# A change to a kernel

A Trainium2 kernel in Tile. Each change is traced through the code before it is run; then its result is given, and at the end why.

## The inputs

From the reference program:

~~~python
D_MODEL = 1024
BATCH = 1
SEQ = 512
DEPTH = 1
CTX_LEN = 256
GRID_W = 64
A_HEADS = 4
A_DK = 128
A_DV = 128
A_KW = A_HEADS * A_DK
A_VW = A_HEADS * A_DV
A_CHUNK = 64
B_WIDTH = 512
HYENA_ORDER = 2
HYENA_SHORT = 3
HYENA_EMB = 33
HYENA_BANDS = (HYENA_EMB - 1) // 2
HYENA_FFN = 64
HYENA_FAST_DECAY = 0.3
HYENA_SLOW_DECAY = 1.5
HYENA_TARGET = 1e-2
HYENA_SHIFT = 0.05
HYENA_L1_EPS = 1e-6
D_FF = 2816
N_MOD = 9
RMS_EPS = 1e-6
COL_V = 0
COL_FFW = COL_V + A_VW
COL_FBW = COL_FFW + A_KW
COL_Q = COL_FBW + A_KW
COL_G = COL_Q + A_KW
COL_HY = COL_G + A_VW
COL_MERGE = COL_HY + 3 * B_WIDTH
IN_COLS = COL_MERGE + 2 * D_MODEL
kernel_name = 'hgrn2_hyena_macaron_dit_layer'
_drawn_inputs = setup_inputs
def setup_inputs(seed: int = 0) -> dict:
    key = jax.random.key(seed)
    ks = jax.random.split(key, 32)
    nrm = jax.random.normal
    f32 = jnp.float32
    d = D_MODEL
    return {
        'x': nrm(ks[0], (BATCH, SEQ, d), f32),
        'c': nrm(ks[1], (BATCH, d), f32),
        'ctx': nrm(ks[2], (BATCH, CTX_LEN, d), f32),
        'c_ctx': nrm(ks[3], (d,), f32),
        'mod_w': nrm(ks[4], (DEPTH, d, N_MOD * d), f32) * d ** -0.5,
        'mod_b': nrm(ks[5], (DEPTH, N_MOD * d), f32) * 0.01,
        'ffn_w_gate': nrm(ks[6], (DEPTH, 2, d, D_FF), f32) * d ** -0.5,
        'ffn_w_up': nrm(ks[7], (DEPTH, 2, d, D_FF), f32) * d ** -0.5,
        'ffn_w_down': nrm(ks[8], (DEPTH, 2, D_FF, d), f32) * D_FF ** -0.5,
        'w_in': nrm(ks[9], (DEPTH, d, IN_COLS), f32) * d ** -0.5,
        'hgrn_lb_logits': nrm(ks[10], (DEPTH + 1, 2, A_KW), f32) * 0.1,
        'hgrn_norm_w': 1.0 + 0.1 * nrm(ks[11], (DEPTH, A_DV), f32),
        'hyena_conv_w': nrm(ks[12], (DEPTH, HYENA_SHORT, 3 * B_WIDTH), f32) * HYENA_SHORT ** -0.5,
        'hyena_conv_b': nrm(ks[13], (DEPTH, 3 * B_WIDTH), f32) * 0.01,
        'hyena_w1': nrm(ks[14], (DEPTH, HYENA_EMB, HYENA_FFN), f32) * HYENA_EMB ** -0.5,
        'hyena_b1': nrm(ks[15], (DEPTH, HYENA_FFN), f32) * 0.1,
        'hyena_freq1': 1.0 + 0.1 * nrm(ks[16], (DEPTH, HYENA_FFN), f32),
        'hyena_w2': nrm(ks[17], (DEPTH, HYENA_FFN, HYENA_FFN), f32) * HYENA_FFN ** -0.5,
        'hyena_b2': nrm(ks[18], (DEPTH, HYENA_FFN), f32) * 0.1,
        'hyena_freq2': 1.0 + 0.1 * nrm(ks[19], (DEPTH, HYENA_FFN), f32),
        'hyena_w3': nrm(ks[20], (DEPTH, HYENA_FFN, HYENA_ORDER * 2 * B_WIDTH), f32) * HYENA_FFN ** -0.5,
        'hyena_bias': nrm(ks[21], (DEPTH, HYENA_ORDER, B_WIDTH), f32),
        'w_proj_a': nrm(ks[22], (DEPTH, A_VW, d), f32) * A_VW ** -0.5,
        'w_proj_b': nrm(ks[23], (DEPTH, B_WIDTH, d), f32) * B_WIDTH ** -0.5,
        'w_out': nrm(ks[24], (DEPTH, d, d), f32) * d ** -0.5,
        'final_norm_w': 1.0 + 0.1 * nrm(ks[25], (d,), f32),
    }
def setup_inputs(seed=0):
    import zlib
    import numpy as np
    out = dict(_drawn_inputs(seed))
    spreads = {}
    factors = {'ctx': 26.515,
     'c_ctx': 8.0,
     'mod_b': 3.46,
     'hgrn_lb_logits': 21.868,
     'hgrn_norm_w': 2.971,
     'hyena_conv_b': 8.0,
     'hyena_freq1': 6.401,
     'hyena_freq2': 29.19}
    for name, (base, spread) in spreads.items():
        noise = np.random.default_rng([zlib.crc32(name.encode()), seed]).standard_normal(out[name].shape)
        drawn = base * np.exp(spread * noise) if base else spread * noise
        out[name] = __import__('jax').numpy.asarray(drawn.astype(out[name].dtype))
    for name, factor in factors.items():
        out[name] = (out[name] * factor).astype(out[name].dtype)
    return out
~~~

## The kernel

This version passes the check below. Parts that the changes do not touch are left out, as marked.

~~~python
import math
from contextlib import ExitStack
import numpy as np
import concourse.bass as bass
import concourse.tile as tile
from concourse import mybir
from concourse._compat import with_exitstack
F32 = mybir.dt.float32
F32R = mybir.dt.float32r
BF16 = mybir.dt.bfloat16
U8 = mybir.dt.uint8
AF = mybir.ActivationFunctionType
ALU = mybir.AluOpType
PSUM = bass.MemoryType.PSUM
DRAM = bass.MemoryType.DRAM
P = 128
L = 512
C = 256
T = L + C
D = 1024
KT = D // P
FT = 22
NH = 4
GROUPS = ((0, 8), (8, 15), (15, 22))
EPS = 1e-6
GRID_W = 64
EMB = 33
TWO_PI_A = 6.28125
TWO_PI_B = 2.0 * math.pi - 6.28125
MAGIC = 12582912.0
PI_IN = 3.1415925
MT_FFW, MT_FBW, MT_Q, MT_G, MT_HY, MT_MA, MT_MB = 4, 8, 12, 16, 20, 32, 40
S_MODB, S_LB, S_NW, S_CW, S_CB, S_FNW = 0, 72, 88, 89, 125, 137
S_COLS = 145
class Clock:
    def __init__(self):
        self.pe = 0.0
        self.vec = 0.0
    def step(self, cost):
        pe, vec = cost
        self.pe += pe
        if vec:
            self.vec = max(self.vec, self.pe) + vec
    def fill(self, filler):
        c = next(filler, None)
        if c is None:
            return False
        self.pe += c[0]
        self.vec = max(self.vec, self.pe - c[0]) + c[1]
        return True
    def run(self, chains, filler, start, width=1, slack=0.6):
        todo, live = list(enumerate(chains)), []
# ... lines 53 to 66 left out
def layer_kernel(ctx: ExitStack, tc: tile.TileContext, a: dict, out: bass.AP):
    nc = tc.nc
    V, A, G, PE = nc.vector, nc.scalar, nc.gpsimd, nc.tensor
    const = ctx.enter_context(tc.tile_pool(name="const", bufs=1))
    wp = ctx.enter_context(tc.tile_pool(name="wp", bufs=1))
    mx = ctx.enter_context(tc.tile_pool(name="mx", bufs=1))
    psp = ctx.enter_context(tc.tile_pool(name="psp", bufs=1, space=PSUM))
    dr = ctx.enter_context(tc.tile_pool(name="dr", bufs=1, space=DRAM))
    def ps(name):
        return psp.tile([P, 512], F32, tag="ps", name=name, bufs=8)
    def c8(name, dims, dt=F32):
        return mx.tile([P] + dims, dt, tag="c8", name=name, bufs=8)
    def c4(name, dims, dt=F32):
        return mx.tile([P] + dims, dt, tag="c4", name=name, bufs=8)
    def c2(name, dims, dt=F32):
        return mx.tile([P] + dims, dt, tag="c2", name=name, bufs=15)
    def c1(name, dims, dt=F32):
        return mx.tile([P] + dims, dt, tag="c1", name=name, bufs=8)
    def load(dst, src):
        nc.sync.dma_start(out=dst, in_=src)
    def store(dst, src):
        nc.sync.dma_start(out=dst, in_=src)
    def split(hi, lo, x):
        A.copy(hi, x)
        V.tensor_tensor(out=lo, in0=x, in1=hi.bitcast(F32), op=ALU.subtract)
    def raw_tile(name):
        return wp.tile([P, 1024], F32, tag="wraw", name=name, bufs=3)
    RING, ONE8, TWO4 = range(3)
    hold = lambda x, kinds: [y + (k,) for y, k in zip(x, kinds)]
    plan = []
    for g, (f0, f1) in enumerate(GROUPS):
        plan += [(a[w][0, ft], 1024) for ft in range(f0, f1) for w in ("wg", "wu")]
        down = [(a["wd"][0, dm, :, f0 * P:f1 * P], (f1 - f0) * P) for dm in range(KT)]
        plan += hold(down, [ONE8] * 3 + [RING] * 5) + down[3:6] if g == len(GROUPS) - 1 else down
    plan += [None] * 52
    plan += [(a["w_pa"][i], 1024) for i in range(4)]
    plan += hold([(a["w_out"][dm], 1024) for dm in range(KT)], [ONE8] * 2 + [TWO4] * 4 + [RING] * 2)
    for g, (f0, f1) in enumerate(GROUPS):
        gu = [(a[w][1, ft], 1024) for ft in range(f0, f1) for w in ("wg", "wu")]
# ... lines 106 to 116 left out
    def allowed(f):
        if f[0] == "z":
            return f[1] == 0 or (state["conv"] and f[1] - state["heads"] < 3)
        if f[0] == "pb":
            return ("z", 3, 1) in state["done"] and state["heads"] > 1
        return True
# ... lines 123 to 138 left out
    def prefetch(ahead=2):
        while wstate["next"] < len(plan) and len(wstate["held"]) < ahead:
            src, cols, *kind = plan[wstate["next"]] or choose()
            wstate["next"] += 1
            raw = raw_tile("wraw")
            load(raw[:, :cols], src)
            if kind == [ONE8]:
                both = c8("wkeep", [2, 1024], F32R)
                hi, lo = both[:, 0], both[:, 1]
            elif kind == [TWO4]:
                hi, lo = (c4("wkeep", [1024], F32R) for _ in range(2))
            else:
                hi = wp.tile([P, 1024], F32R, tag="whi", name="whi", bufs=3)
                lo = wp.tile([P, 1024], F32R, tag="wlo", name="wlo", bufs=3)
            split(hi[:, :cols], lo[:, :cols], raw[:, :cols])
            wstate["held"].append((hi, lo))
    def weights(ahead=2):
        prefetch(max(ahead, 1))
        return wstate["held"].pop(0)
    def mm3(outs, whi, wlo, xs, first, last):
        for o, (xhi, xlo) in zip(outs, xs):
            PE.matmul(o, whi, xhi, start=first, stop=False)
            PE.matmul(o, whi, xlo, start=False, stop=False)
        for o, (xhi, xlo) in zip(outs, xs):
            PE.matmul(o, wlo, xhi, start=False, stop=last)
    sm = const.tile([P, S_COLS], F32, name="sm")
    load(sm, a["smalls"])
    cT = const.tile([P, KT, 2], F32, name="cT")
    load(cT, a["cT"])
    cvr = mx.tile([1, 2 * D], F32, tag="c8", name="cvr", bufs=8)
    load(cvr, a["cvec"])
    pe_r = const.tile([P, 4, 8], F32, name="pe_r")
    load(pe_r, a["pos_r"])
    pe_c = c1("pe_c", [4, 64])
    load(pe_c, a["pos_c"])
    ident = const.tile([P, P], F32, name="ident")
    load(ident, a["ident"])
    ones = const.tile([P, P], F32, name="ones")
    V.memset(ones, 1.0)
    eps_t = const.tile([P, 1], F32, name="eps_t")
    V.memset(eps_t, EPS)
    m_lat = const.tile([P, 72], F32, name="m_lat")
    m_ctx = const.tile([P, 40], F32, name="m_ctx")
    h2s = const.tile([64, 516], F32, name="h2s")
    sm64 = const.tile([64, 68], F32, name="sm64")
    masks = const.tile([P, 7, P], U8, name="masks")
    nhi = const.tile([P, KT, L], F32R, name="nhi")
    nlo = const.tile([P, KT, L], F32R, name="nlo")
    h_dram = dr.tile([P, KT, L], F32, name="h_dram")
    k_dram = dr.tile([2, 2, 2, P, 4 * 256], F32, name="k_dram")
    x1_dram = dr.tile([4, P, 512], F32, name="x1_dram")
    x2_dram = dr.tile([4, P, L], F32, name="x2_dram")
    th_dram = dr.tile([16, P, L], F32, name="th_dram")
    oa_dram = dr.tile([NH, P, L], F32, name="oa_dram")
    sg_dram = dr.tile([NH, P, L], F32, name="sg_dram")
    hl = [c8("hl", [4, L]) for _ in range(2)]
    hc = c8("hc", [KT, C])
    for i in range(2):
        load(hl[i], a["xT"][:, 4 * i:4 * i + 4])
    load(hc, a["ctxT"])
    lbt = const.tile([P, 6, 8], F32, name="lbt")
    l0, l1 = sm[:, S_LB:S_LB + 8], sm[:, S_LB + 8:S_LB + 16]
    V.tensor_tensor(out=lbt[:, 0], in0=l0, in1=l1, op=ALU.max)
    V.tensor_tensor(out=lbt[:, 1], in0=l0, in1=lbt[:, 0], op=ALU.subtract)
    V.tensor_tensor(out=lbt[:, 2], in0=l1, in1=lbt[:, 0], op=ALU.subtract)
    A.activation(lbt[:, 1:3], lbt[:, 1:3], AF.Exp)
    V.tensor_tensor(out=lbt[:, 3], in0=lbt[:, 1], in1=lbt[:, 2], op=ALU.add)
    V.reciprocal(out=lbt[:, 3], in_=lbt[:, 3])
    V.tensor_tensor(out=lbt[:, 0], in0=lbt[:, 1], in1=lbt[:, 3], op=ALU.mult)
    V.tensor_scalar(out=lbt[:, 4], in0=lbt[:, 0], scalar1=-0.5, scalar2=0.5, op0=ALU.mult, op1=ALU.add)
    V.tensor_scalar(out=lbt[:, 5], in0=lbt[:, 0], scalar1=0.5, scalar2=0.5, op0=ALU.mult, op1=ALU.add)
    lb_c1, lb_c0 = lbt[:, 4], lbt[:, 5]
    lb_n1 = const.tile([P, 8], F32, name="lb_n1")
    V.tensor_scalar_mul(out=lb_n1, in0=lb_c1, scalar1=-1.0)
    A.activation(cT, cT, AF.Silu)
    cvb = c8("cvb", [2, D])
    for i in range(4):
        p_ = ps("ps_cv")
        PE.matmul(p_, ones[0:1, :], cvr[:, i * 512:i * 512 + 512], start=True, stop=True)
        A.activation(cvb[:, i // 2, (i % 2) * 512:(i % 2) * 512 + 512], p_, AF.Silu)
    junk = c8("junk", [2048])
    def mod_tile(j, dm, both, alloc=None):
        raw = alloc("wmod", [1024]) if alloc else raw_tile("wmod")
        load(raw, a["mod_w"][j * 8 + dm])
        col = j * 8 + dm
        for i, m in enumerate((m_lat, m_ctx) if both else (m_lat,)):
            V.scalar_tensor_tensor(out=junk[:, 0:1024], in0=raw, scalar=1.0, in1=cvb[:, i], op0=ALU.mult, op1=ALU.mult,
                                   accum_out=m[:, col:col + 1])
    def mod_fin(j, both):
        cs = slice(j * 8, j * 8 + 8)
        for m in (m_lat, m_ctx) if both else (m_lat,):
            V.tensor_tensor(out=m[:, cs], in0=m[:, cs], in1=sm[:, S_MODB + j * 8:S_MODB + j * 8 + 8], op=ALU.add)
            if j in (1, 4, 7):
                V.tensor_scalar_add(out=m[:, cs], in0=m[:, cs], scalar1=1.0)
            if j in (2, 5, 8):
                V.tensor_scalar_mul(out=m[:, cs], in0=m[:, cs], scalar1=0.5)
    def mod_steps():
        for j in range(2, 9):
            for dm in range(8):
                mod_tile(j, dm, j < 5)
                if dm == 7:
                    mod_fin(j, j < 5)
                yield
    def hk(hs, kt):
        return hs[kt // 4][:, kt % 4] if isinstance(hs, list) else hs[:, kt]
    def sq_add(acc, x, kt, alloc, n, eng=None):
        if kt == 0:
            A.activation(acc, x, AF.Square)
            return
        t = alloc("sq", [n])
        A.activation(t, x, AF.Square)
        if eng is G:
            G.tensor_tensor(out=acc, in0=acc, in1=t, op=ALU.add)
        else:
            V.tensor_tensor(out=acc, in0=acc, in1=t, op=ALU.add)
    def rstd_steps(acc, n, name, res):
        k = n // P
        p_ = ps("ps_sum")
        for c in range(k):
            PE.matmul(p_[:, c:c + 1], acc[:, c * P:c * P + P], ones[:, 0:1], start=True, stop=True)
        rr = const.tile([P, 4], F32, tag="rr", name="rr", bufs=2)
        A.activation(rr[:, 0:k], p_[:, 0:k], AF.Sqrt, bias=eps_t, scale=1.0 / D)
        V.reciprocal(out=rr[:, 0:k], in_=rr[:, 0:k])
        dg = c2("dg", [4, P])
        for c in range(k):
            V.tensor_scalar_mul(out=dg[:, c], in0=ident, scalar1=rr[:, c:c + 1])
        yield
        pr = ps("ps_rb")
        for c in range(k):
            PE.matmul(pr[:, c * P:c * P + P], ones, dg[:, c], start=True, stop=True)
        r = (c2 if n > 256 else c1)(name, [n])
        A.copy(r, pr[:, 0:n])
        res.append(r)
        yield
    def modulate(hs, r, s, ohi, olo, m, js, jm, alloc, on_pool=False):
        n = s.stop - s.start
        for kt in range(KT):
            cs = m[:, jm * 8 + kt:jm * 8 + kt + 1]
            ch = m[:, js * 8 + kt:js * 8 + kt + 1]
            t = alloc("mt", [n])
            if on_pool:
                G.tensor_tensor(out=t, in0=hk(hs, kt)[:, s], in1=r, op=ALU.mult)
                A.activation(t, t, AF.Identity, bias=ch, scale=cs)
                A.copy(ohi[:, kt, s], t)
                G.tensor_tensor(out=olo[:, kt, s], in0=t, in1=ohi[:, kt, s].bitcast(F32), op=ALU.subtract)
            else:
                V.scalar_tensor_tensor(out=t, in0=hk(hs, kt)[:, s], scalar=cs, in1=r, op0=ALU.mult, op1=ALU.mult)
                A.activation(ohi[:, kt, s], t, AF.Identity, bias=ch)
                V.scalar_tensor_tensor(out=olo[:, kt, s], in0=t, scalar=ch, in1=ohi[:, kt, s].bitcast(F32),
                                       op0=ALU.add, op1=ALU.subtract)
            yield
    def norm_steps(acc, hs, s, ohi, olo, m, js, jm, alloc, on_pool=False):
        res = []
        yield from rstd_steps(acc, s.stop - s.start, "r", res)
        yield from modulate(hs, res[0], s, ohi, olo, m, js, jm, alloc, on_pool)
    def adv(gen, n=1):
        for _ in range(n):
            next(gen, None)
    LS, CS_ = slice(0, L), slice(0, C)
    def gate_up(ws, xs, pss):
        whi, wlo = ws
        for kt in range(KT):
            ks = slice(kt * P, kt * P + P)
            mm3(pss, whi[:, ks], wlo[:, ks], [(hi[:, kt, s], lo[:, kt, s]) for hi, lo, s in xs], kt == 0, kt == KT - 1)
    def hidden(pg, pu, n, alloc, alloc2):
        sg = alloc("sg", [n])
        md = alloc("md", [n])
        mid = alloc2("mid", [2, n], F32R)
        A.activation(sg, pg, AF.Silu)
        V.tensor_tensor(out=md, in0=pu, in1=sg, op=ALU.mult)
        split(mid[:, 0], mid[:, 1], md)
        return mid
    def down(ws, mids, outs):
        whi, wlo = ws
        nf = len(mids)
        for i in range(nf):
            ks = slice(i * P, i * P + P)
            mm3(outs, whi[:, ks], wlo[:, ks], mids[i], i == 0, i == nf - 1)
    def residual(hs, dm, s, p_, m, jg):
        x = hk(hs, dm)[:, s]
        V.scalar_tensor_tensor(out=x, in0=p_, scalar=m[:, jg * 8 + dm:jg * 8 + dm + 1], in1=x, op0=ALU.mult, op1=ALU.add)
    chi = c8("chi", [KT, C], F32R)
    clo = c8("clo", [KT, C], F32R)
    acc = c2("acc", [L])
    accc = c1("accc", [C])
    for kt in range(KT):
        v3 = hk(hl, kt).rearrange("p (r w) -> p r w", w=GRID_W)
        if kt < 4:
            e = pe_r[:, kt, :].unsqueeze(2).broadcast_to([P, 8, GRID_W])
        else:
            e = pe_c[:, kt - 4, :].unsqueeze(1).broadcast_to([P, 8, GRID_W])
        V.tensor_tensor(out=v3, in0=v3, in1=e, op=ALU.add)
        sq_add(acc, hk(hl, kt), kt, c2, L, G)
    for kt in range(KT):
        sq_add(accc, hc[:, kt], kt, c1, C, G)
    rl, rx = [], []
    stats = [rstd_steps(acc, L, "r", rl), rstd_steps(accc, C, "rc", rx)]
    pm1 = [ps("ps_m1") for _ in range(2)]
    for i in range(8):
        mod_tile(0, i, True, c4)
        raw = c4("wmod1", [1024])
        load(raw, a["mod_w1"][i])
        for q in range(2):
            PE.matmul(pm1[q][0:2, :], cT[:, i], raw[:, q * 512:q * 512 + 512], start=i == 0, stop=i == 7)
        if i >= 6:
            adv(stats[0])
            adv(stats[1])
    mrow = mx.tile([2, D], F32, tag="c8", name="mrow", bufs=8)
    for q in range(2):
        A.copy(mrow[:, q * 512:q * 512 + 512], pm1[q][0:2, :])
    prefetch()
    p_ = ps("ps_mt")
    for dm in range(8):
        PE.matmul(p_[:, 2 * dm:2 * dm + 2], mrow[:, dm * P:dm * P + P], ident[0:2, 0:2], start=True, stop=True)
    pv = p_[:, 0:16].rearrange("p (d i) -> p d i", i=2)
    V.tensor_copy(m_lat[:, 8:16], pv[:, :, 0])
    V.tensor_copy(m_ctx[:, 8:16], pv[:, :, 1])
    mod_fin(1, True)
    mod_fin(0, True)
    g1 = modulate(hl, rl[0], LS, nhi, nlo, m_lat, 0, 1, c2)
    g2 = modulate(hc, rx[0], CS_, chi, clo, m_ctx, 0, 1, c1, True)
    for _ in range(KT):
        adv(g1)
        adv(g2)
    def filter_net():
        mf = raw_tile("mf")
        load(mf[:, 0:896], a["masks"])
        V.tensor_copy(masks.rearrange("p l s -> p (l s)"), mf[:, 0:896])
        load(sm64, a["smalls64"])
        zw = raw_tile("zw")
        load(zw[0:EMB, 0:512], a["zT"])
        load(zw[0:EMB, 512:576], a["hy_w1"])
        yield
        def sine_layer(dst, p_, b, fr):
            u, kk = junk[0:64, 1024:1536], junk[0:64, 1536:2048]
            V.tensor_scalar(out=u, in0=p_[:64, :], scalar1=b, scalar2=fr, op0=ALU.add, op1=ALU.mult)
            V.tensor_scalar(out=kk, in0=u, scalar1=1.0 / (2.0 * math.pi), scalar2=MAGIC, op0=ALU.mult, op1=ALU.add)
            V.tensor_scalar_sub(out=kk, in0=kk, scalar1=MAGIC)
            V.scalar_tensor_tensor(out=u, in0=kk, scalar=-TWO_PI_A, in1=u, op0=ALU.mult, op1=ALU.add)
            V.scalar_tensor_tensor(out=u, in0=kk, scalar=-TWO_PI_B, in1=u, op0=ALU.mult, op1=ALU.add)
            V.tensor_scalar(out=u, in0=u, scalar1=PI_IN, scalar2=-PI_IN, op0=ALU.min, op1=ALU.max)
            A.activation(dst, u, AF.Sin)
        p1 = ps("ps_f1")
        PE.matmul(p1[:64, :], zw[0:EMB, 512:576], zw[0:EMB, 0:512], start=True, stop=True)
        h1 = raw_tile("h1")[0:64, 0:512]
        sine_layer(h1, p1, sm64[:, 64:65], sm64[:, 65:66])
        yield
        p2 = ps("ps_f2")
        PE.matmul(p2[:64, :], sm64[:, 0:64], h1, start=True, stop=True)
        V.memset(h2s[:, 0:1], 0.0)
        sine_layer(h2s[:, 1:513], p2, sm64[:, 66:67], sm64[:, 67:68])
        yield
    def background():
        mods = mod_steps()
        for _ in filter_net():
            yield
            adv(mods)
            yield
            adv(mods)
            yield
        yield from mods
    bg = background()
    lat_x, ctx_x = (nhi, nlo, LS), (chi, clo, CS_)
    for gi, (f0, f1) in enumerate(GROUPS):
        ml, mc = [], []
        for ft in range(f0, f1):
            pss = []
            for _ in range(2):
                pl, pc = ps("ps_gl"), ps("ps_gc")
                gate_up(weights(), [lat_x, ctx_x], [pl, pc[:, 0:C]])
                pss.append((pl, pc[:, 0:C]))
            ml.append(hidden(pss[0][0], pss[1][0], L, c2, c4))
            mc.append(hidden(pss[0][1], pss[1][1], C, c1, c2))
            adv(bg, 1 if ft < 3 else 3)
        lx = [[(x[:, 0], x[:, 1])] for x in ml]
        cx = [[(x[:, 0], x[:, 1])] for x in mc]
        if gi < len(GROUPS) - 1:
            for dm in range(KT):
                pl, pc = ps("ps_dl"), ps("ps_dc")
                down(weights(), [x + y for x, y in zip(lx, cx)], [pl, pc[:, 0:C]])
                residual(hl, dm, LS, pl, m_lat, 2)
                residual(hc, dm, CS_, pc[:, 0:C], m_ctx, 2)
            continue
        for _ in bg:
            pass
        acc = c2("acc", [L])
        kept = []
        for dm in range(KT):
            pl = ps("ps_dl")
            kept.append(weights(min(2, KT - dm)))
            down(kept[dm], lx, [pl])
            residual(hl, dm, LS, pl, m_lat, 2)
            sq_add(acc, hk(hl, dm), dm, c2, L)
            store(h_dram[:, dm], hk(hl, dm))
        accc = c1("accc", [C])
        nl = norm_steps(acc, hl, LS, nhi, nlo, m_lat, 3, 4, c2)
        for n, dm in enumerate((6, 7, 0, 1, 2, 3, 4, 5)):
            pc = ps("ps_dc")
            prefetch(1 if n == 0 else 2)
            down(weights() if n >= 5 else kept[dm], cx, [pc[:, 0:C]])
            if n >= 1:
                adv(nl, 1 if n < 3 else 2)
# ... lines 441 to 443 left out
    deferred = []
    def flush(all_=False):
        for d in list(deferred):
            d[0] -= 1
            if d[0] <= 0 or all_:
                deferred.remove(d)
                d[1]()
    PU = 8 * 3 * 0.2158
# ... lines 452 to 460 left out
                vts["ps"] = [ps("ps_v") for _ in range(6)]
# ... lines 462 to 494 left out
        xs = [lat_x, ctx_x] if kind == "z" and f[2] < 2 else [lat_x]
        pss = [ps("ps_w")] + [ps("ps_wc")[:, 0:C] for _ in xs[1:]]
        whi, wlo = weights()
        cost = PU / 2 if len(xs) == 1 else PU * 0.77
        for kt in range(KT):
# ... lines 500 to 503 left out
        pc = pss[0]
# ... lines 505 to 560 left out
    def fill_all():
        for _ in range(52):
            prefetch()
            f = chosen.pop(0)
            for c in fill_tile(f):
                yield c
                flush()
            state["done"].add(f)
        flush(True)
    fill = fill_all()
    ck = Clock()
    def need(f):
        while f not in state["done"]:
            ck.fill(fill)
        flush(True)
# ... lines 576 to 578 left out
    def context_norm():
        yield 0.0, 8.0
        for _ in norm_steps(accc, hc, CS_, chi, clo, m_ctx, 3, 4, c1):
            yield 0.2, 1.2
    fhi = c8("fhi", [4, 2, 256], F32R)
    flo = c8("flo", [4, 2, 256], F32R)
    for i in range(4):
        raw = raw_tile("traw")
        load(raw[:, 0:512], a["dft"][i].rearrange("p j f -> p (j f)"))
        split(fhi[:, i].rearrange("p j f -> p (j f)"), flo[:, i].rearrange("p j f -> p (j f)"), raw[:, 0:512])
    def ftab(par, cs, j, f):
        s = slice(f * P, f * P + P)
        return fhi[:, par * 2 + cs, j, s], flo[:, par * 2 + cs, j, s]
    def filters():
        def operands(hh, o):
            cs = slice(hh * 256, hh * 256 + 256)
            w3 = mx.tile([64, 2, 256], F32, tag="c2", name="w3", bufs=15)
            load(w3, a["hy_w3"][:, 2 * o:2 * o + 2, cs])
            hyb = c1("hyb", [256])
            load(hyb, a["hy_bias"][o, cs].partition_broadcast(P))
            wl = mx.tile([1, 256], F32, tag="c1", name="wl", bufs=8)
            load(wl, a["win_last"][:, cs])
            return w3, hyb, wl
        def window(hh, q4):
            win = c2("win", [2, 256])
            load(win, a["win"][hh, q4])
            return win
# ... lines 606 to 609 left out
        for u, (hh, o) in enumerate(units):
# ... lines 611 to 646 left out
                la = mx.tile([1, 256], F32, tag="c1", name="la", bufs=8)
# ... lines 648 to 682 left out
    for i in range(2):
        raw = raw_tile("traw")
        load(raw[:, 0:512], a["dft"][4 + i].rearrange("p j f -> p (j f)"))
        split(ihi[:, i].rearrange("p j f -> p (j f)"), ilo[:, i].rearrange("p j f -> p (j f)"), raw[:, 0:512])
    def itab(par, cs, j, s):
        if par == 0:
            return ihi[:, cs, j, s], ilo[:, cs, j, s]
        return fhi[:, 2 + cs, j, s], flo[:, 2 + cs, j, s]
# ... lines 691 to 769 left out
    def view(tl, off, dims):
        return bass.AP(tensor=tl.tensor, offset=tl.offset + off, ap=[tl.ap[0]] + [list(d) for d in dims])
    oa = {}
    def head(hd):
        hs = slice(hd * P, hd * P + P)
        F, KR, q_ = (heads[hd][k] for k in ("F", "KR", "q"))
        vt = lambda c: vts["v"][c // 2][:, c % 2, hs]
        QA = c4("QA", [2, L])
# ... lines 778 to 780 left out
        V.tensor_tensor(out=kd, in0=KR[:, 0, 0:L], in1=KR[:, 1, 0:L], op=ALU.add)
        yield 0.0, 2.0
        sc = c2("sc", [4, P])
        p_ = ps("ps_s")
# ... lines 785 to 787 left out
        V.tensor_tensor(out=sc, in0=p_.rearrange("p (c t) -> p c t", c=4),
                        in1=ident.unsqueeze(1).broadcast_to([P, 4, P]), op=ALU.mult)
        tcur, nb = F, T
        def merged(lv):
            b = 1 << lv
            km = c2("km", [L])
            A.copy(km.rearrange("p (j h i) -> p j h i", h=2, i=b),
                   view(KR, 0, ([2 * b, L // (2 * b)], [T + b, 2], [1, b])))
            return km
# ... lines 797 to 830 left out
        for its in items[::-1]:
# ... lines 832 to 839 left out
        S = [St[:, 0], St[:, 1]]
        p_ = ps("ps_s0")
# ... lines 842 to 862 left out
        ssq = const.tile([P, 4], F32, tag="ssq", name="ssq", bufs=2)
# ... lines 864 to 866 left out
        A.activation(ssq, ssq, AF.Sqrt, bias=eps_t, scale=1.0 / P)
        V.reciprocal(out=ssq, in_=ssq)
        on = c2("on", [4, P])
# ... lines 870 to 877 left out
        V.scalar_tensor_tensor(out=g_, in0=pt, scalar=sm[:, S_NW:S_NW + 1], in1=g_, op0=ALU.mult, op1=ALU.mult)
# ... lines 879 to 894 left out
    for _ in fill:
        pass
    ysp = [[c8("ysp", [4, L], F32R) for _ in range(2)] for _ in range(2)]
    for i in range(4):
        whi, wlo = weights()
        for k2 in range(2):
# ... lines 901 to 909 left out
            split(ysp[0][dm // 4][:, dm % 4], ysp[1][dm // 4][:, dm % 4], th)
    hn = [c8("hn", [4, L]) for _ in range(2)]
    HS = (slice(0, 256), slice(256, 512))
    accs, kept = [], []
    for half, s in enumerate(HS):
        ac = c1("ach", [256])
        accs.append(ac)
        n0 = norm_steps(accs[0], hn, HS[0], nhi, nlo, m_lat, 6, 7, c1)
        for n, dm in enumerate(range(KT) if half == 0 else (6, 7, 0, 1, 2, 3, 4, 5)):
            if half == 0:
                kept.append(weights(min(2, KT - dm)))
            elif n >= 4:
                prefetch(2 if n < 6 else 4)
# ... lines 923 to 936 left out
    early, kept = [], []
    adv(n0, 8)
    n1 = norm_steps(accs[1], hn, HS[1], nhi, nlo, m_lat, 6, 7, c1)
    for i in range(4):
        early.append(ps("ps_e1"))
        kept.append(weights(4 - i))
        gate_up(kept[i], [(nhi, nlo, HS[0])], [early[i][:, HS[0]]])
        adv(n1, 1 if i < 2 else 8)
    for kt in range(KT):
        ks = slice(kt * P, kt * P + P)
        for i in range(4):
            mm3([early[i][:, HS[1]]], kept[i][0][:, ks], kept[i][1][:, ks], [(nhi[:, kt, HS[1]], nlo[:, kt, HS[1]])],
                kt == 0, kt == KT - 1)
    for gi, (f0, f1) in enumerate(GROUPS):
        ml = []
        for ft in range(f0, f1):
            if ft < 2:
                pss = early[2 * ft:2 * ft + 2]
            else:
                pss = []
                for _ in range(2):
                    pl = ps("ps_gl")
# ... lines 959 to 968 left out
        accs, kept = [], []
        def finish(half):
            s = HS[half]
            r = []
            yield from rstd_steps(accs[half], 256, "r", r)
            for dm in range(KT):
                t = c1("fo", [256])
                V.scalar_tensor_tensor(out=t, in0=hk(hn, dm)[:, s], scalar=sm[:, S_FNW + dm:S_FNW + dm + 1], in1=r[0],
                                       op0=ALU.mult, op1=ALU.mult)
                load(out[dm, :, s], t)
                yield
        for half, s in enumerate(HS):
            ac = c1("ach", [256])
            accs.append(ac)
            hx = [[(x[:, 0, s], x[:, 1, s])] for x in ml]
            fin = finish(0)
            for n, dm in enumerate(range(KT) if half == 0 else (6, 7, 0, 1, 2, 3, 4, 5)):
                pl = ps("ps_dl")
                if half == 0:
# ... lines 988 to 994 left out
        for _ in finish(1):
# ... lines 996 to 1022 left out
    ac = np.arange(GRID_W, dtype=f32)[:, None] * omega
# ... lines 1024 to 1027 left out
    masks = np.stack([(x >> l) == 1 for l in range(7)], axis=1).astype(f32)
# ... lines 1029 to 1033 left out
def _arrays(i):
    i = {k: np.asarray(v) for k, v in i.items()}
    def fmaj(w):
        n = w.shape[-1] // 128
        return w.reshape(-1, 128, n, 128).transpose(2, 1, 0, 3).reshape(n, 128, -1)
# ... lines 1039 to 1047 left out
    smalls64 = np.concatenate([
        i["hyena_w2"][0], i["hyena_b1"][0][:, None], i["hyena_freq1"][0][:, None],
        i["hyena_b2"][0][:, None], i["hyena_freq2"][0][:, None]], axis=1)
    d = {
        "xT": i["x"][0].T.reshape(8, 128, 512).transpose(1, 0, 2),
        "ctxT": i["ctx"][0].T.reshape(8, 128, 256).transpose(1, 0, 2),
        "cvec": np.stack([i["c"][0], i["c_ctx"]]).reshape(1, 2048),
        "cT": np.stack([i["c"][0], i["c_ctx"]]).reshape(2, 8, 128).transpose(2, 1, 0),
        "mod_w1": i["mod_w"][0][:, 1024:2048].reshape(8, 128, 1024),
        "smalls": smalls, "smalls64": smalls64,
        "mod_w": i["mod_w"][0].T.reshape(72, 128, 1024),
        "wg": np.stack([fmaj(w) for w in i["ffn_w_gate"][0]]),
        "wu": np.stack([fmaj(w) for w in i["ffn_w_up"][0]]),
        "wd": np.stack([fmaj(w) for w in i["ffn_w_down"][0]]),
        "w_in": fmaj(w_in),
# ... lines 1063 to 1072 left out
def _build(arrays):
    import concourse.bacc as bacc
    nc = bacc.Bacc("TRN2", target_bir_lowering=False, num_devices=1)
    aps = {k: nc.dram_tensor(f"in_{k}", v.shape, mybir.dt.from_np(v.dtype), kind="ExternalInput").ap()
           for k, v in arrays.items()}
    out = nc.dram_tensor("out_T", (8, 128, 512), F32, kind="ExternalOutput").ap()
    with tile.TileContext(nc, schedule_with_timeline_sim=True) as tc:
        layer_kernel(tc, aps, out)
    return nc
def kernel(**inputs):
    from concourse.bass_utils import run_bass_kernel_spmd
    arrays = _arrays(inputs)
    nc = _build(arrays)
    r = run_bass_kernel_spmd(nc, [{f"in_{k}": v for k, v in arrays.items()}], core_ids=[0])
    o = np.asarray(r.results[0]["out_T"]).reshape(1024, 512)
    return np.ascontiguousarray(o.T)[None]
~~~

## The check

Each version is built for the chip and then run in the instruction-level simulator with its race detector on. The run must end, and the outputs must be finite and agree with the reference within bounds. A version can fail by a data race, a semaphore race, a deadlock, NaN or inf, wrong values, a read of memory that it has not written, or a refusal by the build. The simulator fills memory that was never written with NaN and refuses most reads of bytes that still belong to an earlier tile. Tile gives a tile its slot at its first write; tiles of one tag take their slots in the order in which the code first writes them, while other ready work may be reordered; a deadlock over slots is found when the kernel is built.

## Change 1, to the kernel above

~~~diff
--- before.py
+++ after.py
@@ -95,7 +95,8 @@
     hold = lambda x, kinds: [y + (k,) for y, k in zip(x, kinds)]
     plan = []
     for g, (f0, f1) in enumerate(GROUPS):
-        plan += [(a[w][0, ft], 1024) for ft in range(f0, f1) for w in ("wg", "wu")]
+        gu = [(a[w][0, ft], 1024) for ft in range(f0, f1) for w in ("wg", "wu")]
+        plan += hold(gu[:4], [RING] * 3 + [TWO4]) + gu[4:] if g == 0 else gu
         down = [(a["wd"][0, dm, :, f0 * P:f1 * P], (f1 - f0) * P) for dm in range(KT)]
         plan += hold(down, [ONE8] * 3 + [RING] * 5) + down[3:6] if g == len(GROUPS) - 1 else down
     plan += [None] * 52
@@ -163,11 +164,9 @@
             PE.matmul(o, wlo, xhi, start=False, stop=last)
     sm = const.tile([P, S_COLS], F32, name="sm")
     load(sm, a["smalls"])
-    cT = const.tile([P, KT, 2], F32, name="cT")
+    cT = c1("cT", [KT, 2])
     load(cT, a["cT"])
-    cvr = mx.tile([1, 2 * D], F32, tag="c8", name="cvr", bufs=8)
-    load(cvr, a["cvec"])
-    pe_r = const.tile([P, 4, 8], F32, name="pe_r")
+    pe_r = c1("pe_r", [4, 8])
     load(pe_r, a["pos_r"])
     pe_c = c1("pe_c", [4, 64])
     load(pe_c, a["pos_c"])
@@ -175,6 +174,10 @@
     load(ident, a["ident"])
     ones = const.tile([P, P], F32, name="ones")
     V.memset(ones, 1.0)
+    pick = const.tile([P, 4, 4], F32, name="pick")
+    V.memset(pick, 0.0)
+    for c in range(4):
+        V.memset(pick[:, c, c:c + 1], 1.0)
     eps_t = const.tile([P, 1], F32, name="eps_t")
     V.memset(eps_t, EPS)
     m_lat = const.tile([P, 72], F32, name="m_lat")
@@ -195,73 +198,79 @@
     hc = c8("hc", [KT, C])
     for i in range(2):
         load(hl[i], a["xT"][:, 4 * i:4 * i + 4])
-    load(hc, a["ctxT"])
+    cvb = c8("cvb", [2, D])
+    load(cvb, a["cvec"].partition_broadcast(P))
+    A.activation(cT, cT, AF.Silu)
+    A.activation(cvb, cvb, AF.Silu)
     lbt = const.tile([P, 6, 8], F32, name="lbt")
-    l0, l1 = sm[:, S_LB:S_LB + 8], sm[:, S_LB + 8:S_LB + 16]
-    V.tensor_tensor(out=lbt[:, 0], in0=l0, in1=l1, op=ALU.max)
-    V.tensor_tensor(out=lbt[:, 1], in0=l0, in1=lbt[:, 0], op=ALU.subtract)
-    V.tensor_tensor(out=lbt[:, 2], in0=l1, in1=lbt[:, 0], op=ALU.subtract)
-    A.activation(lbt[:, 1:3], lbt[:, 1:3], AF.Exp)
-    V.tensor_tensor(out=lbt[:, 3], in0=lbt[:, 1], in1=lbt[:, 2], op=ALU.add)
-    V.reciprocal(out=lbt[:, 3], in_=lbt[:, 3])
-    V.tensor_tensor(out=lbt[:, 0], in0=lbt[:, 1], in1=lbt[:, 3], op=ALU.mult)
-    V.tensor_scalar(out=lbt[:, 4], in0=lbt[:, 0], scalar1=-0.5, scalar2=0.5, op0=ALU.mult, op1=ALU.add)
-    V.tensor_scalar(out=lbt[:, 5], in0=lbt[:, 0], scalar1=0.5, scalar2=0.5, op0=ALU.mult, op1=ALU.add)
     lb_c1, lb_c0 = lbt[:, 4], lbt[:, 5]
     lb_n1 = const.tile([P, 8], F32, name="lb_n1")
-    V.tensor_scalar_mul(out=lb_n1, in0=lb_c1, scalar1=-1.0)
-    A.activation(cT, cT, AF.Silu)
-    cvb = c8("cvb", [2, D])
-    for i in range(4):
-        p_ = ps("ps_cv")
-        PE.matmul(p_, ones[0:1, :], cvr[:, i * 512:i * 512 + 512], start=True, stop=True)
-        A.activation(cvb[:, i // 2, (i % 2) * 512:(i % 2) * 512 + 512], p_, AF.Silu)
+    def recurrence_bounds():
+        l0, l1 = sm[:, S_LB:S_LB + 8], sm[:, S_LB + 8:S_LB + 16]
+        V.tensor_tensor(out=lbt[:, 0], in0=l0, in1=l1, op=ALU.max)
+        V.tensor_tensor(out=lbt[:, 1], in0=l0, in1=lbt[:, 0], op=ALU.subtract)
+        V.tensor_tensor(out=lbt[:, 2], in0=l1, in1=lbt[:, 0], op=ALU.subtract)
+        tc.keep_in_program_order(A.activation(lbt[:, 1:3], lbt[:, 1:3], AF.Exp))
+        V.tensor_tensor(out=lbt[:, 3], in0=lbt[:, 1], in1=lbt[:, 2], op=ALU.add)
+        V.reciprocal(out=lbt[:, 3], in_=lbt[:, 3])
+        V.tensor_tensor(out=lbt[:, 0], in0=lbt[:, 1], in1=lbt[:, 3], op=ALU.mult)
+        V.tensor_scalar(out=lbt[:, 4], in0=lbt[:, 0], scalar1=-0.5, scalar2=0.5, op0=ALU.mult, op1=ALU.add)
+        V.tensor_scalar(out=lbt[:, 5], in0=lbt[:, 0], scalar1=0.5, scalar2=0.5, op0=ALU.mult, op1=ALU.add)
+        V.tensor_scalar_mul(out=lb_n1, in0=lb_c1, scalar1=-1.0)
     junk = c8("junk", [2048])
-    def mod_tile(j, dm, both, alloc=None):
-        raw = alloc("wmod", [1024]) if alloc else raw_tile("wmod")
-        load(raw, a["mod_w"][j * 8 + dm])
-        col = j * 8 + dm
-        for i, m in enumerate((m_lat, m_ctx) if both else (m_lat,)):
-            V.scalar_tensor_tensor(out=junk[:, 0:1024], in0=raw, scalar=1.0, in1=cvb[:, i], op0=ALU.mult, op1=ALU.mult,
-                                   accum_out=m[:, col:col + 1])
-    def mod_fin(j, both):
-        cs = slice(j * 8, j * 8 + 8)
-        for m in (m_lat, m_ctx) if both else (m_lat,):
-            V.tensor_tensor(out=m[:, cs], in0=m[:, cs], in1=sm[:, S_MODB + j * 8:S_MODB + j * 8 + 8], op=ALU.add)
-            if j in (1, 4, 7):
-                V.tensor_scalar_add(out=m[:, cs], in0=m[:, cs], scalar1=1.0)
-            if j in (2, 5, 8):
-                V.tensor_scalar_mul(out=m[:, cs], in0=m[:, cs], scalar1=0.5)
+    def dot(raw, i, res):
+        return V.scalar_tensor_tensor(out=junk[:, 0:1024], in0=raw, scalar=1.0, in1=cvb[:, i], op0=ALU.mult, op1=ALU.mult,
+                               accum_out=res)
     def mod_steps():
         for j in range(2, 9):
-            for dm in range(8):
-                mod_tile(j, dm, j < 5)
-                if dm == 7:
-                    mod_fin(j, j < 5)
+            ms = (m_lat, m_ctx) if j < 5 else (m_lat,)
+            for dm in range(0, KT, 2):
+                raw = c8("wmod", [2, 1024])
+                nc.gpsimd.dma_start(out=raw, in_=a["mod_w"][j * 8 + dm:j * 8 + dm + 2].rearrange("n p k -> p n k"))
                 yield
+                for k in range(2):
+                    for i, m in enumerate(ms):
+                        col = j * 8 + dm + k
+                        tc.keep_in_program_order(dot(raw[:, k], i, m[:, col:col + 1]))
+                if dm == KT - 2:
+                    cs = slice(j * 8, j * 8 + 8)
+                    for m in ms:
+                        V.tensor_tensor(out=m[:, cs], in0=m[:, cs], in1=sm[:, S_MODB + j * 8:S_MODB + j * 8 + 8],
+                                        op=ALU.add)
+                        if j in (4, 7):
+                            V.tensor_scalar_add(out=m[:, cs], in0=m[:, cs], scalar1=1.0)
+                        if j in (2, 5, 8):
+                            V.tensor_scalar_mul(out=m[:, cs], in0=m[:, cs], scalar1=0.5)
+            yield
+    LS, CS_ = slice(0, L), slice(0, C)
     def hk(hs, kt):
         return hs[kt // 4][:, kt % 4] if isinstance(hs, list) else hs[:, kt]
-    def sq_add(acc, x, kt, alloc, n, eng=None):
-        if kt == 0:
-            A.activation(acc, x, AF.Square)
+    def sq_add(acc, x, n, alloc, cols):
+        if n == 0:
+            acc.append(alloc("acc", [cols]))
+            A.activation(acc[0], x, AF.Square)
             return
-        t = alloc("sq", [n])
+        t = alloc("sq", [cols])
         A.activation(t, x, AF.Square)
-        if eng is G:
-            G.tensor_tensor(out=acc, in0=acc, in1=t, op=ALU.add)
+        if n == KT - 1:
+            acc.append(t)
         else:
-            V.tensor_tensor(out=acc, in0=acc, in1=t, op=ALU.add)
+            V.tensor_tensor(out=acc[0], in0=acc[0], in1=t, op=ALU.add)
     def rstd_steps(acc, n, name, res):
         k = n // P
         p_ = ps("ps_sum")
-        for c in range(k):
-            PE.matmul(p_[:, c:c + 1], acc[:, c * P:c * P + P], ones[:, 0:1], start=True, stop=True)
+        parts = [(x, c) for x in acc for c in range(k)]
+        for n_, (x, c) in enumerate(parts):
+            PE.matmul(p_[:, 0:k], x[:, c * P:c * P + P], pick[:, c, 0:k], start=n_ == 0, stop=n_ == len(parts) - 1)
+        yield from rstd_of(p_, k, name, res)
+    def rstd_of(p_, k, name, res):
+        n = k * P
         rr = const.tile([P, 4], F32, tag="rr", name="rr", bufs=2)
         A.activation(rr[:, 0:k], p_[:, 0:k], AF.Sqrt, bias=eps_t, scale=1.0 / D)
         V.reciprocal(out=rr[:, 0:k], in_=rr[:, 0:k])
         dg = c2("dg", [4, P])
-        for c in range(k):
-            V.tensor_scalar_mul(out=dg[:, c], in0=ident, scalar1=rr[:, c:c + 1])
+        V.tensor_tensor(out=dg[:, 0:k], in0=ident.unsqueeze(1).broadcast_to([P, k, P]),
+                        in1=rr[:, 0:k].unsqueeze(2).broadcast_to([P, k, P]), op=ALU.mult)
         yield
         pr = ps("ps_rb")
         for c in range(k):
@@ -270,34 +279,25 @@
         A.copy(r, pr[:, 0:n])
         res.append(r)
         yield
-    def modulate(hs, r, s, ohi, olo, m, js, jm, alloc, on_pool=False):
-        n = s.stop - s.start
-        for kt in range(KT):
-            cs = m[:, jm * 8 + kt:jm * 8 + kt + 1]
-            ch = m[:, js * 8 + kt:js * 8 + kt + 1]
-            t = alloc("mt", [n])
-            if on_pool:
-                G.tensor_tensor(out=t, in0=hk(hs, kt)[:, s], in1=r, op=ALU.mult)
-                A.activation(t, t, AF.Identity, bias=ch, scale=cs)
-                A.copy(ohi[:, kt, s], t)
-                G.tensor_tensor(out=olo[:, kt, s], in0=t, in1=ohi[:, kt, s].bitcast(F32), op=ALU.subtract)
-            else:
-                V.scalar_tensor_tensor(out=t, in0=hk(hs, kt)[:, s], scalar=cs, in1=r, op0=ALU.mult, op1=ALU.mult)
-                A.activation(ohi[:, kt, s], t, AF.Identity, bias=ch)
-                V.scalar_tensor_tensor(out=olo[:, kt, s], in0=t, scalar=ch, in1=ohi[:, kt, s].bitcast(F32),
-                                       op0=ALU.add, op1=ALU.subtract)
-            yield
-    def norm_steps(acc, hs, s, ohi, olo, m, js, jm, alloc, on_pool=False):
+    def modulate(kt, hs, r, s, ohi, olo, ch, cs, alloc):
+        t = alloc("mt", [s.stop - s.start])
+        V.scalar_tensor_tensor(out=t, in0=hk(hs, kt)[:, s], scalar=cs, in1=r, op0=ALU.mult, op1=ALU.mult)
+        A.activation(ohi[:, kt, s], t, AF.Identity, bias=ch)
+        V.scalar_tensor_tensor(out=olo[:, kt, s], in0=t, scalar=ch, in1=ohi[:, kt, s].bitcast(F32),
+                               op0=ALU.add, op1=ALU.subtract)
+    def norm_steps(acc, hs, s, ohi, olo, m, js, jm, alloc):
         res = []
         yield from rstd_steps(acc, s.stop - s.start, "r", res)
-        yield from modulate(hs, res[0], s, ohi, olo, m, js, jm, alloc, on_pool)
+        for kt in range(KT):
+            ch, cs = (m[:, j * 8 + kt:j * 8 + kt + 1] for j in (js, jm))
+            modulate(kt, hs, res[0], s, ohi, olo, ch, cs, alloc)
+            yield
     def adv(gen, n=1):
         for _ in range(n):
             next(gen, None)
-    LS, CS_ = slice(0, L), slice(0, C)
-    def gate_up(ws, xs, pss):
+    def gate_up(ws, xs, pss, kts=range(KT)):
         whi, wlo = ws
-        for kt in range(KT):
+        for kt in kts:
             ks = slice(kt * P, kt * P + P)
             mm3(pss, whi[:, ks], wlo[:, ks], [(hi[:, kt, s], lo[:, kt, s]) for hi, lo, s in xs], kt == 0, kt == KT - 1)
     def hidden(pg, pu, n, alloc, alloc2):
@@ -319,53 +319,62 @@
         V.scalar_tensor_tensor(out=x, in0=p_, scalar=m[:, jg * 8 + dm:jg * 8 + dm + 1], in1=x, op0=ALU.mult, op1=ALU.add)
     chi = c8("chi", [KT, C], F32R)
     clo = c8("clo", [KT, C], F32R)
-    acc = c2("acc", [L])
-    accc = c1("accc", [C])
-    for kt in range(KT):
+    def moved(kt):
+        w0, w1 = c4("wm0", [1024]), c4("wm1", [1024])
+        load(w0, a["mod_w"][kt])
+        load(w1, a["mod_w1"][kt])
+        return w0, w1
+    mods = [moved(0)]
+    prefetch(2)
+    mods.append(moved(1))
+    prefetch(4)
+    mods.append(moved(2))
+    load(hc, a["ctxT"])
+    def grid(kt):
         v3 = hk(hl, kt).rearrange("p (r w) -> p r w", w=GRID_W)
         if kt < 4:
             e = pe_r[:, kt, :].unsqueeze(2).broadcast_to([P, 8, GRID_W])
         else:
             e = pe_c[:, kt - 4, :].unsqueeze(1).broadcast_to([P, 8, GRID_W])
         V.tensor_tensor(out=v3, in0=v3, in1=e, op=ALU.add)
-        sq_add(acc, hk(hl, kt), kt, c2, L, G)
-    for kt in range(KT):
-        sq_add(accc, hc[:, kt], kt, c1, C, G)
+    def squares(x, kts, alloc, n, eng):
+        acc = alloc("acc", [n])
+        for kt in kts:
+            t = acc if kt == kts[0] else alloc("sq", [n])
+            A.activation(t, hk(x, kt), AF.Square)
+            if t is not acc:
+                eng.tensor_tensor(out=acc, in0=acc, in1=t, op=ALU.add)
+        return acc
     rl, rx = [], []
-    stats = [rstd_steps(acc, L, "r", rl), rstd_steps(accc, C, "rc", rx)]
-    pm1 = [ps("ps_m1") for _ in range(2)]
-    for i in range(8):
-        mod_tile(0, i, True, c4)
-        raw = c4("wmod1", [1024])
-        load(raw, a["mod_w1"][i])
-        for q in range(2):
-            PE.matmul(pm1[q][0:2, :], cT[:, i], raw[:, q * 512:q * 512 + 512], start=i == 0, stop=i == 7)
-        if i >= 6:
-            adv(stats[0])
-            adv(stats[1])
-    mrow = mx.tile([2, D], F32, tag="c8", name="mrow", bufs=8)
-    for q in range(2):
-        A.copy(mrow[:, q * 512:q * 512 + 512], pm1[q][0:2, :])
-    prefetch()
-    p_ = ps("ps_mt")
-    for dm in range(8):
-        PE.matmul(p_[:, 2 * dm:2 * dm + 2], mrow[:, dm * P:dm * P + P], ident[0:2, 0:2], start=True, stop=True)
-    pv = p_[:, 0:16].rearrange("p (d i) -> p d i", i=2)
-    V.tensor_copy(m_lat[:, 8:16], pv[:, :, 0])
-    V.tensor_copy(m_ctx[:, 8:16], pv[:, :, 1])
-    mod_fin(1, True)
-    mod_fin(0, True)
-    g1 = modulate(hl, rl[0], LS, nhi, nlo, m_lat, 0, 1, c2)
-    g2 = modulate(hc, rx[0], CS_, chi, clo, m_ctx, 0, 1, c1, True)
-    for _ in range(KT):
-        adv(g1)
-        adv(g2)
+    acc = []
+    for kts, eng in ((range(4), G), (range(4, 8), V)):
+        for kt in kts:
+            grid(kt)
+        acc.append(squares(hl, kts, c2, L, eng))
+    for _ in rstd_steps(acc, L, "r", rl):
+        pass
+    m01 = c1("m01", [KT, 2, 2])
+    def first_norm(kt):
+        w0, w1 = mods.pop(0)
+        p_ = ps("ps_m1")
+        for i in range(KT):
+            PE.matmul(p_[:, 0:2], w1[:, i * P:i * P + P], cT[:, i], start=i == 0, stop=i == KT - 1)
+        for i in range(2):
+            dot(w0, i, m01[:, kt, 0, i:i + 1])
+        b0, b1 = (sm[:, S_MODB + 8 * j + kt:S_MODB + 8 * j + kt + 1] for j in range(2))
+        V.tensor_scalar_add(out=m01[:, kt, 0], in0=m01[:, kt, 0], scalar1=b0)
+        V.tensor_scalar(out=m01[:, kt, 1], in0=p_[:, 0:2], scalar1=b1, scalar2=1.0, op0=ALU.add, op1=ALU.add)
+        if kt + 3 < KT:
+            mods.append(moved(kt + 3))
+        modulate(kt, hl, rl[0], LS, nhi, nlo, m01[:, kt, 0, 0:1], m01[:, kt, 1, 0:1], c2)
     def filter_net():
-        mf = raw_tile("mf")
-        load(mf[:, 0:896], a["masks"])
-        V.tensor_copy(masks.rearrange("p l s -> p (l s)"), mf[:, 0:896])
+        mf = c8("mf", [896])
+        load(mf, a["masks"])
         load(sm64, a["smalls64"])
-        zw = raw_tile("zw")
+        yield
+        V.tensor_copy(masks.rearrange("p l s -> p (l s)"), mf)
+        yield
+        zw = c8("zw", [2048])
         load(zw[0:EMB, 0:512], a["zT"])
         load(zw[0:EMB, 512:576], a["hy_w1"])
         yield
@@ -380,8 +389,9 @@
             A.activation(dst, u, AF.Sin)
         p1 = ps("ps_f1")
         PE.matmul(p1[:64, :], zw[0:EMB, 512:576], zw[0:EMB, 0:512], start=True, stop=True)
-        h1 = raw_tile("h1")[0:64, 0:512]
+        h1 = zw[0:64, 1024:1536]
         sine_layer(h1, p1, sm64[:, 64:65], sm64[:, 65:66])
+        yield
         yield
         p2 = ps("ps_f2")
         PE.matmul(p2[:64, :], sm64[:, 0:64], h1, start=True, stop=True)
@@ -390,26 +400,53 @@
         yield
     def background():
         mods = mod_steps()
-        for _ in filter_net():
-            yield
+        for _ in range(5):
             adv(mods)
             yield
-            adv(mods)
-            yield
+        yield from filter_net()
         yield from mods
     bg = background()
     lat_x, ctx_x = (nhi, nlo, LS), (chi, clo, CS_)
     for gi, (f0, f1) in enumerate(GROUPS):
         ml, mc = [], []
+        first = []
+        if gi == 0:
+            kept = [weights(4 - i) for i in range(4)]
+            first_norm(0)
+            pl = [ps("ps_gl") for _ in range(4)]
+            for kt in range(KT):
+                if kt + 1 < KT:
+                    first_norm(kt + 1)
+                if kt == 3:
+                    accc = squares(hc, range(KT), c1, C, G)
+                if kt == 5:
+                    for _ in rstd_steps([accc], C, "rc", rx):
+                        pass
+                if kt >= 6:
+                    for k2 in range(4 * kt - 24, 4 * kt - 20):
+                        modulate(k2, hc, rx[0], CS_, chi, clo, m01[:, k2, 0, 1:2], m01[:, k2, 1, 1:2], c1)
+                for i in range(4):
+                    gate_up(kept[i], [lat_x], [pl[i]], (kt,))
+            pc = []
+            for i in range(4):
+                pc.append(ps("ps_gc")[:, 0:C])
+                gate_up(kept[i], [ctx_x], [pc[i]])
+                if i == 0:
+                    recurrence_bounds()
+            prefetch(2)
+            first = list(zip(pl, pc))
         for ft in range(f0, f1):
             pss = []
             for _ in range(2):
+                if first:
+                    pss.append(first.pop(0))
+                    continue
                 pl, pc = ps("ps_gl"), ps("ps_gc")
                 gate_up(weights(), [lat_x, ctx_x], [pl, pc[:, 0:C]])
                 pss.append((pl, pc[:, 0:C]))
+                adv(bg)
             ml.append(hidden(pss[0][0], pss[1][0], L, c2, c4))
             mc.append(hidden(pss[0][1], pss[1][1], C, c1, c2))
-            adv(bg, 1 if ft < 3 else 3)
         lx = [[(x[:, 0], x[:, 1])] for x in ml]
         cx = [[(x[:, 0], x[:, 1])] for x in mc]
         if gi < len(GROUPS) - 1:
@@ -418,10 +455,11 @@
                 down(weights(), [x + y for x, y in zip(lx, cx)], [pl, pc[:, 0:C]])
                 residual(hl, dm, LS, pl, m_lat, 2)
                 residual(hc, dm, CS_, pc[:, 0:C], m_ctx, 2)
+                adv(bg)
             continue
         for _ in bg:
             pass
-        acc = c2("acc", [L])
+        acc = []
         kept = []
         for dm in range(KT):
             pl = ps("ps_dl")
@@ -430,7 +468,7 @@
             residual(hl, dm, LS, pl, m_lat, 2)
             sq_add(acc, hk(hl, dm), dm, c2, L)
             store(h_dram[:, dm], hk(hl, dm))
-        accc = c1("accc", [C])
+        accc = []
         nl = norm_steps(acc, hl, LS, nhi, nlo, m_lat, 3, 4, c2)
         for n, dm in enumerate((6, 7, 0, 1, 2, 3, 4, 5)):
             pc = ps("ps_dc")
@@ -912,7 +950,7 @@
     HS = (slice(0, 256), slice(256, 512))
     accs, kept = [], []
     for half, s in enumerate(HS):
-        ac = c1("ach", [256])
+        ac = []
         accs.append(ac)
         n0 = norm_steps(accs[0], hn, HS[0], nhi, nlo, m_lat, 6, 7, c1)
         for n, dm in enumerate(range(KT) if half == 0 else (6, 7, 0, 1, 2, 3, 4, 5)):
@@ -943,10 +981,8 @@
         gate_up(kept[i], [(nhi, nlo, HS[0])], [early[i][:, HS[0]]])
         adv(n1, 1 if i < 2 else 8)
     for kt in range(KT):
-        ks = slice(kt * P, kt * P + P)
         for i in range(4):
-            mm3([early[i][:, HS[1]]], kept[i][0][:, ks], kept[i][1][:, ks], [(nhi[:, kt, HS[1]], nlo[:, kt, HS[1]])],
-                kt == 0, kt == KT - 1)
+            gate_up(kept[i], [(nhi, nlo, HS[1])], [early[i][:, HS[1]]], (kt,))
     for gi, (f0, f1) in enumerate(GROUPS):
         ml = []
         for ft in range(f0, f1):
@@ -975,10 +1011,10 @@
                 t = c1("fo", [256])
                 V.scalar_tensor_tensor(out=t, in0=hk(hn, dm)[:, s], scalar=sm[:, S_FNW + dm:S_FNW + dm + 1], in1=r[0],
                                        op0=ALU.mult, op1=ALU.mult)
-                load(out[dm, :, s], t)
+                store(out[dm, :, s], t)
                 yield
         for half, s in enumerate(HS):
-            ac = c1("ach", [256])
+            ac = []
             accs.append(ac)
             hx = [[(x[:, 0, s], x[:, 1, s])] for x in ml]
             fin = finish(0)
@@ -1051,9 +1087,9 @@
     d = {
         "xT": i["x"][0].T.reshape(8, 128, 512).transpose(1, 0, 2),
         "ctxT": i["ctx"][0].T.reshape(8, 128, 256).transpose(1, 0, 2),
-        "cvec": np.stack([i["c"][0], i["c_ctx"]]).reshape(1, 2048),
+        "cvec": np.stack([i["c"][0], i["c_ctx"]]),
         "cT": np.stack([i["c"][0], i["c_ctx"]]).reshape(2, 8, 128).transpose(2, 1, 0),
-        "mod_w1": i["mod_w"][0][:, 1024:2048].reshape(8, 128, 1024),
+        "mod_w1": fmaj(i["mod_w"][0][:, 1024:2048]),
         "smalls": smalls, "smalls64": smalls64,
         "mod_w": i["mod_w"][0].T.reshape(72, 128, 1024),
         "wg": np.stack([fmaj(w) for w in i["ffn_w_gate"][0]]),
~~~

### Trace

1. The diff, in its order.
 - Plan: the first four weights of group 0 become RING, RING, RING, TWO4 (two c4 tiles).
 - `cT`, `pe_r` move from const to tag c1; `cvr` goes; `pick` [P,4,4] is new in const.
 - `cvb` is filled by a broadcast DMA and Silu in place; the `lbt` arithmetic moves into `recurrence_bounds`.
 - `mod_tile`/`mod_fin` become `dot` and a two-tile `mod_steps` with c8 `wmod`, loaded on the gpsimd queue.
 - `sq_add` takes a list and keeps the last square; `rstd_steps` accumulates through `pick`; `modulate` handles one kt; `gate_up` takes `kts`.
 - The opening is rebuilt with `moved`, `grid`, `squares`, `first_norm`, `m01`; the filter net stages in c8; `bg` is advanced at new places.
 - Later halves use lists for `ac`; `cvec` and `mod_w1` change layout.

2. c4 has 8 slots. First writes run `moved(0)` 2, `moved(1)` 2, the TWO4 hi and lo 2, `moved(2)` 2: 8 in all. Does `moved(3)` block? It is issued in `first_norm(0)` after that call's `dot` and its eight matmuls, which are the last readers of pair 0, so two slots come free. Pair 7 is issued in `first_norm(4)` after pair 4's readers. Group 0 then holds eight `mid` tiles in c4. The first is written by `hidden` for ft=0, after `first_norm(7)` and after `gate_up(kept[3], [ctx_x], ...)`, the last readers of the other c4 tiles. Eight mids fit.

3. Ring slots: whi and wlo have 3 each. `prefetch(2)` then `prefetch(4)` hold RING, RING, RING, TWO4. `weights(4 - i)` asks for 4, 3, 2, 1 held and finds exactly that, so nothing new is fetched. The next `prefetch(2)` follows the ctx `gate_up` calls, the last readers. The fourth `wraw` reuses the first after its split. That order closes.

4. c8 has 8 slots: `hl` twice, `cvb`, `hc`, `junk`, `chi`, `clo` make 7, leaving one for `wmod`, `mf`, `zw` in turn. Does one of these overlap the next for ever? Advance 1 loads pair 0; advance 2 issues its dots and then loads pair 1; advance 5 issues pair 3's dots, finishes j=2 and stops at the extra `yield` with nothing loaded. Then `mf` is loaded, copied, and `zw` loaded; the last reader of `zw` is the p2 matmul through `h1`. Then j=3 begins. One slot is enough.

5. Does `bg` still need that slot when ONE8 tiles arrive? Yields: 5 + 6 + 30 = 41. Advances: group 0 gates 16 − 4 = 12, downs 8, group 1 gates 14, downs 8: 42. `bg` ends before group 2, whose last gate `weights()` fetches the first ONE8. `cvb` and `junk` are then dead, so 5 + 3 = 8.

6. Are the modulation columns ready? `residual(..., m_lat, 2)` first runs after 12 advances; j=2 ends at advance 5. j=3 and j=4 end before advance 42. Columns 0 to 15 of `m_lat` and `m_ctx` are no longer written; the printed readers of j=0 and 1 use `m01`.

7. `m01` values. `fmaj` gives w1[p, i·128+c] = W[i·128+p, kt·128+c], so the sum over i of `w1[:, i*P:i*P+P]` transposed times `cT[:, i]` is [128, 2] for output tile kt. `mod_w[kt]` is row block j=0. Bias columns 0+kt and 8+kt of `S_MODB` match, and the scale adds 1.0. At kt=6, `first_norm(7)` runs first, then ctx tiles 0 to 3; kt=7 does 4 to 7. Every `m01` byte is written before it is read. The mixed pointer and immediate scalars of the `tensor_scalar` fit the scalar operands that the Trainium skill describes for the Vector engine.

8. PSUM: `pl` holds four banks, and each `ps_m1`, `ps_sum`, `ps_rb` is transient. After kt=7, four `ps_gc` bring the total to 8. No further `ps` tile is written before `hidden` reads the first pairs; `first` pops four for ft=0 and 1. Each `pl` group owns a bank: start at kt=0 only, stop at kt=7.

9. `rstd_steps` sends all parts into `p_[:, 0:k]` with start once. With L and two parts there are 8 matmuls; `pick[:, c]` is 1 in column c and 0 elsewhere, so column c gets its chunk and the others add zero. By the Trainium skill's page on PSUM, the first flagged matmul clears the bank's bits, overwrites its k columns and sets their bits, and the later ones add. One group is open in the bank, so the sum is right. `ident` and `rr` broadcast to [P,k,P] rebuild the diagonals.

10. `sq_add` lists: at n=0 an accumulator is appended, at n=7 the last square. Do generators see a half-filled list? `norm_steps(acc, ...)` is lazy; `nl` is first advanced after all eight dm. `n0` and `finish(0)` take the list object, and printed `adv(nl)` starts after it is full. The argument positions of `sq_add` match the old ones. Its calls for `accc` and `ac` are in omitted lines, as are the advances inside the later halves.

11. c1 has 8 slots: `cT`, `pe_r`, `pe_c`, `m01`, then `accc`, `sq`, `rc`, `mt`. `pe_r` and `pe_c` die in `grid`; at most `cT`, `m01`, `accc`, `rc` are long-lived. Later `accc` holds two slots until `context_norm`, one more than before. Of the filters' c1 tiles, `hyb`, `wl`, `la` are printed; how they interleave is in omitted `run`. Both parts free up before `r` is written. No cycle appears in the printed lines.

12. Operands: `G.tensor_tensor` in `squares` touches SBUF only. The gpsimd DMA of `wmod` casts nothing. The `cvec` broadcast yields [P,2,1024] and matches `cvb`. `lbt` is written once, in group 0, before any head. `zw[0:64, 1024:1536]` is written by the sine layer before p2 reads it. `tc.keep_in_program_order` takes instructions; its behaviour is not shown. `junk` columns 0:1024 and 1024:2048 stay disjoint and are tracked.

13. Weighing: no certain fault emerged. The riskiest new access is the c4 pool filled to exactly 8 by three moved pairs and the TWO4 pair; it is closed by `if kt + 3 < KT: mods.append(moved(kt + 3))` standing after that pair's readers. Residual doubt lies in c1 pressure in omitted chains and the ordering call. The forecast is a pass.

Verdict before the run: it passes the check (chance of passing: 82 in 100).

### Result

The version passed the check.

## Why change 1 passed

A near version deadlocked:

~~~text
DeadlockException: Deadlock detected!
Tile mf_1068 (needed by I-1069, InstDMACopy from kernel.py::86) is waiting for a slot of tag 'c8' of pool 'mx' (bufs=8); all of that tag's slots are held by chi_115, clo_116, cvb_108, hc_105, hl_103, hl_104, junk_114, wmod_1010.
Tile whi_1420 (needed by I-1422, InstTensorCopy from kernel.py::90) is waiting for a slot of tag 'whi' (without tag= or offset=, a tile's tag is its name) of pool 'wp' (bufs=3); all of that tag's slots are held by whi_1219, whi_1284, whi_1354.
[cut]
~~~

From that version to this one:

~~~diff
--- before.py
+++ after.py
@@ -242,4 +242,5 @@
                         if j in (2, 5, 8):
                             V.tensor_scalar_mul(out=m[:, cs], in0=m[:, cs], scalar1=0.5)
+            yield
     LS, CS_ = slice(0, L), slice(0, C)
     def hk(hs, kt):
~~~

The tightest place is tag `c8` with its 8 slots. While the background runs, seven are held: two `hl`, `hc`, `cvb`, `junk`, `chi`, `clo`. One slot is left, passed between `wmod`, `mf` and `zw`, so each tile's last reader must finish before the next one's first write. The added `yield` at the end of each `j` in `mod_steps` ensures this. Advances 1 to 4 load the four pairs of j=2; advance 5 issues the last pair's dots, finishes j=2 and stops with nothing loaded. Then `filter_net` takes the slot for `mf` and later `zw`, and j=3 starts only after them.

Without that `yield`, advance 5 runs on into j=3 and loads its first `wmod`. Its dots are issued only after all of `filter_net`. The message shows exactly this: `mf_1068` waits for a `c8` slot while the seven tiles and `wmod_1010` hold all eight. The dots that would free `wmod_1010` are wrapped in `tc.keep_in_program_order`, so likely they cannot overtake the `V.tensor_copy` from `mf`; the cut message does not show that edge. The message also shows the wait for `whi_1420`. The deciding rule, a slot freed only after its tile's readers, comes from the message and the code.

On a chip. No chip run of this version is shown, and a pass in the simulator leaves that open.

The trace in hindsight. The forecast was right. Step 4 decided it: it found seven fixed `c8` holders, one rotating slot, and that advance 5 "stops at the extra `yield` with nothing loaded". The message confirms the same seven holders plus one `wmod`. Recounts of step 5 (5 + 6 + 30 = 41 yields, 12 + 8 + 14 + 8 = 42 advances), step 2 (8 `c4` tiles) and step 9 (8 matmuls) agree. Steps 10 and 11 rested partly on left-out lines (`sq_add` calls, `run`), and step 12 left the ordering call open; the pass settles these for the build and the simulator. Step 13 named `c4` as the riskiest access; the near run broke at `c8`.

To carry over. When generators share one remaining slot of a tag, check at each hand-over where the first one pauses: a tile loaded before the pause, with readers issued only on resuming, keeps the slot from the next generator if an ordering such as `tc.keep_in_program_order` keeps those readers from overtaking the next generator's work.
